# A change to a kernel

A Trainium2 kernel in Tile for eight cores. Each change is traced through the code before it is run; then its result is given, and at the end why.

## The inputs

From the reference program:

~~~python
D_MODEL = 2048
BATCH = 1
SEQ = 256
DEPTH = 1
MEM_LEN = 256
CHUNK = 64
EPS = 1e-6
GLA_HEADS = 4
GLA_DK = D_MODEL // 16
GLA_DV = D_MODEL // 8
GLA_QK = GLA_HEADS * GLA_DK
GLA_V = GLA_HEADS * GLA_DV
GLA_RANK = 16
GLA_TAU = 16.0
GDN_HEADS = 8
GDN_DK = D_MODEL // 16
GDN_DV = D_MODEL // 16
GDN_QK = GDN_HEADS * GDN_DK
GDN_V = GDN_HEADS * GDN_DV
CONV_W = 4
XA_HEADS = 4
XA_DH = D_MODEL // 8
XA_W = XA_HEADS * XA_DH
N_BRANCH = 3
D_FF = ((8 * D_MODEL // 3 + 255) // 256) * 256
IN_SIZES = (GLA_QK, GLA_QK, GLA_V, GLA_RANK, GLA_V,
            2 * GDN_QK + GDN_V, GDN_HEADS, GDN_HEADS, GDN_V,
            XA_W, N_BRANCH * D_MODEL)
W_IN_COLS = sum(IN_SIZES)
kernel_name = "hybrid_gla_gdn_memxattn_macaron"
~~~

The reference program's inputs, by name, type and shape, before any split over the cores:

~~~text
x: bfloat16 [1, 256, 2048]
mem: bfloat16 [1, 256, 2048]
n_ffn1_pre: bfloat16 [1, 2048]
w_ffn1_gu: bfloat16 [1, 2048, 11264]
w_ffn1_down: bfloat16 [1, 5632, 2048]
n_ffn1_post: bfloat16 [1, 2048]
n_mix_pre: bfloat16 [1, 2048]
w_in: bfloat16 [1, 2048, 14368]
gla_w_lr2: bfloat16 [1, 16, 512]
gla_b_lr: bfloat16 [1, 512]
gla_norm: bfloat16 [1, 256]
gdn_conv: bfloat16 [1, 4, 3072]
gdn_a_log: bfloat16 [1, 8]
gdn_dt_bias: bfloat16 [1, 8]
gdn_norm: bfloat16 [1, 128]
mem_norm: bfloat16 [1, 2048]
w_mem_kv: bfloat16 [1, 2048, 2048]
w_up_gla: bfloat16 [1, 1024, 2048]
w_up_gdn: bfloat16 [1, 1024, 2048]
w_up_xa: bfloat16 [1, 1024, 2048]
w_out: bfloat16 [1, 2048, 2048]
n_mix_post: bfloat16 [1, 2048]
n_ffn2_pre: bfloat16 [1, 2048]
w_ffn2_gu: bfloat16 [1, 2048, 11264]
w_ffn2_down: bfloat16 [1, 5632, 2048]
n_ffn2_post: bfloat16 [1, 2048]
~~~

## The kernel

This version passes the check below. Parts that the changes do not touch are left out, as marked.

~~~python
import ml_dtypes
import numpy as np
import concourse.bass as bass
from concourse import mybir
BF = mybir.dt.bfloat16
F32 = mybir.dt.float32
OP = mybir.AluOpType
AF = mybir.ActivationFunctionType
AX = mybir.AxisListType
GROUPS = [list(range(8))]
D = 2048
EPS = 1e-6
# ... lines 13 to 28 left out
def _constants():
    i = np.arange(128)
    j, f = i[:, None], i[None, :]
    eye = (j == f)
# ... lines 33 to 36 left out
    mats = [
        eye,
# ... lines 39 to 46 left out
        (j % 16) == (np.arange(240)[None, :] - 112),
    ]
    return np.concatenate([np.asarray(m, np.float32) for m in mats], axis=1).astype(ml_dtypes.bfloat16)
def kernel(tc, ins, outs):
# ... lines 51 to 63 stand in the diff
        def __getattr__(self, op):
            f = getattr(self.eng, op)
            def call(*a, **k):
                o = k["out"] if "out" in k else a[0]
                return issue(self.name, self.fixed + self.rate * size(o), lambda: f(*a, **k))
            return call
    PE = nc.tensor
    DVE = Engine("DVE", nc.vector, 0.07, 0.0009)
    ACT = Engine("ACT", nc.scalar, 0.12, 0.00085)
    def tt(o, a, b, op, eng=None):
        return (eng or DVE).tensor_tensor(out=o, in0=a, in1=b, op=op)
    def ts(o, a, s1, s2, op0, op1=None, eng=None):
        if op1 is None:
            return (eng or DVE).tensor_scalar(out=o, in0=a, scalar1=s1, scalar2=None, op0=op0)
        return (eng or DVE).tensor_scalar(out=o, in0=a, scalar1=s1, scalar2=s2, op0=op0, op1=op1)
    def stt(o, a, s, b, op0, op1):
        return DVE.scalar_tensor_tensor(out=o, in0=a, scalar=s, in1=b, op0=op0, op1=op1)
    tab = {"load": None, "acts": []}
    def order(after, before):
        tc.add_manual_dep(
            after.ins, before.ins.name,
# ... lines 85 to 91 left out
    def act(o, a, f, **kw):
        def go():
            r = nc.scalar.activation(out=o, in_=a, func=f, **kw)
            if f in (AF.Exp, AF.Ln, AF.Silu):
                order(r, tab["load"])
                tab["acts"].append(r)
            return r
        return issue("ACT", (0.22 if "accum_out" in kw else 0.12) + 0.00085 * size(o), go)
    def mm(o, l, r, start=True, stop=True):
        return issue("PE", max(0.21 if r.dtype == F32 else 0.03, size(r) * 0.000514 * (4 if r.dtype == F32 else 1)),
                     lambda: PE.matmul(o, lhsT=l, rhs=r, start=start, stop=stop))
    def transpose(o, a, e):
        return issue("PE", max(0.03, size(o) * 0.000514), lambda: PE.transpose(o, a, e))
# ... lines 105 to 120 left out
    pools = [
        tc.sbuf_pool(name="sb", bufs=1),
        tc.psum_pool(name="ps", bufs=1),
    ]
    sb = pools[0].__enter__()
    psp = pools[1].__enter__()
    def T(name, shape, dt=BF, tag=None, **kw):
        return sb.tile(shape, dt, name=name, tag=tag or name, **kw)
    turn = {}
    def bank(shape, dt, which):
# ... lines 131 to 133 left out
        return psp.tile(shape, dt, name="ps", tag="b%d" % b)
    def acc(shape, dt=F32, which="01"):
        return bank(shape, dt, which)
    def small(shape, dt=F32, which="67"):
        return bank(shape, dt, which)
    order_pe = tc.manual_schedule(engines={mybir.EngineType.PE, mybir.EngineType.Activation, mybir.EngineType.DVE})
# ... lines 140 to 146 stand in the diff
    loads, landed = [], {"n": 0, "t": 1.5}
    def arrive(name):
        while name not in done:
            what, cost, slot = loads[landed["n"]]
            landed["n"] += 1
            landed["t"] = max([landed["t"]] + [done[m] for m in slot if m in done]) + cost
            done[what] = landed["t"] + 0.5
        return done[name]
    def wdma(o, i, cost=None, name=None, slot=()):
        d = SP.dma_start(out=o, in_=i)
        n = int(np.prod(o.shape)) * 2 * (1 if cost is None else cost)
        if pace["on"]:
            left = pace["on"] - n
            for e, m in reversed(wd):
                if left < m:
                    tc.add_manual_dep(
                        d.ins, e.ins.name,
# ... lines 164 to 167 left out
        wd.append((d, n))
        if name is not None:
            loads.append((name, n / 0.31e6, slot))
        return d
# ... lines 172 to 179 stand in the diff
        for t in range(2):
            wdma(xt[t][:, c * 512:(c + 1) * 512], ins["x"][0, t * 128:(t + 1) * 128, c * 512:(c + 1) * 512])
    NC_ = 9 * 128 + 240
    cst = T("cst", [128, NC_])
    cdram = nc.inline_tensor(_constants(), name="cmats")
    nc.scalar.dma_start(out=cst[:, 0:128], in_=cdram[:, 0:128])
    vrow = T("vrow", [32, 128])
# ... lines 187 to 211 stand in the diff
            if before is not None:
                before(kt)
            wdma(wgu[kt // 4][:, kt % 4], w[0, kt * 128:(kt + 1) * 128, :].rearrange("p (g c) -> p g c", g=2)[:, :, bass.ds(ps_ * FC, FC)],
                 None, "%s%d" % (name, kt), (("pd1", "pd1", "pr1", "pr1")[kt // 4],))
        return wgu
    wgu = load_gu(ins["w_ffn1_gu"], "wgu", load_x)
    def load_dn(w, name):
        t = [T("%s%d" % (name, n), [128, 2, D], tag="N%d" % n) for n in (0, 2, 1)]
        for k in (0, 1, 2, 3, 4, 5):
            r = 64 if k == 5 else 128
            wdma(t[k // 2][0:r, k % 2, :], w[0, k * 128:k * 128 + r, :], None, name + str(k), ("gu%d" % (0, 2, 1)[k // 2],))
        return lambda k: t[k // 2][:, k % 2, :]
    wdn = load_dn(ins["w_ffn1_down"], "wdn")
    pace["on"] = WINDOW
    loads.clear()
    memt = [None, None]
    eye, upper, ones = (cst[:, 128 * n:128 * n + 128] for n in range(3))
# ... lines 229 to 234 left out
    transpose(pt[:, 0:32], vrow[:], eye[0:32, 0:32])
# ... lines 236 to 238 left out
    xw = T("xw", [128, 16, 256], tag="A8")
    def transposed(g, dst, src, gains, which="67"):
        p = small([128, 4, 256], BF, which)
        for d in range(4):
# ... lines 243 to 254 stand in the diff
        for t in range(2):
            for c in range(4):
                if (c % 2 == 1) != (eng == "ACT"):
                    continue
                j = junk[:, c % 2 * 512:c % 2 * 512 + 512]
                x = src[t][:, c * 512:(c + 1) * 512]
                if eng == "ACT":
                    act(j, x, AF.Square, accum_out=part[:, t, c:c + 1])
                else:
                    DVE.tensor_tensor_reduce(out=j, in0=x, in1=x, scale=1.0, scalar=0.0, op0=OP.mult, op1=OP.add,
                                             accum_out=part[:, t, c:c + 1])
        yield
    parts = {}
    def row_stats(name, row, which):
        col = T(name + "c", [128, 2], F32)
        DVE.tensor_reduce(out=col[:], in_=parts[name][:], axis=AX.X, op=OP.add)
        rsqrt(col[:], col[:], scale=1.0 / D)
        cb = [T("cb%d" % t, [128, 128], F32) for t in range(2)]
        for t in range(2):
            ts(cb[t][:], onesf, col[:, t:t + 1], None, OP.mult)
        yield 1
        p = small([128, 256], F32, which)
        for t in range(2):
            mm(p[:, t * 128:(t + 1) * 128], cb[t][:], eyef)
# ... lines 279 to 289 stand in the diff
            self.acc = [bank([128, 2, n], F32, "%d" % m) for m in range(5)] + [None]
            self.rhs, self.t0, self.n, self.tail, self.wtail = rhs, t0, n, tail, None
        def step(self, m, kt):
            for g in range(2 if m < 5 else 1):
                w = wg(kt, m, g) if m < 5 else self.wtail(kt)
                mm(self.acc[m][:, g, :], w, self.rhs(kt), start=kt == 0 and g == 0,
# ... lines 296 to 300 left out
        def last(self, kts, rB=None):
            for m in (0, 1, 5, 2, 3, 4):
                if m == 5:
                    self.acc[5] = bank([128, 1, self.n], F32, self.tail)
# ... lines 305 to 309 left out
        def gate(self, m, c, rB):
            n = c.stop - c.start
            o = slice(self.t0 + c.start, self.t0 + c.stop)
            g = T("gs", [128, 256], F32, bufs=2)[:, 0:n]
            u = T("us", [128, 256], BF, tag="sq", bufs=2)[:, 0:n] if rB is not None and m < 5 else None
            r = 128 if m < 5 else 64
            pg = self.acc[m][:, 0, c]
            if rB is not None:
                tt(g, pg, rB[:, o], OP.mult)
                act(g[0:r], g[0:r], AF.Silu)
                if m < 5:
                    tt(u, self.acc[m][:, 1, c], rB[:, o], OP.mult)
            else:
                sigmoid(g[0:r], pg[0:r], [r, n], tmp=g[0:r])
                tt(g[0:r], g[0:r], pg[0:r], OP.mult)
            if m == 5:
                up = g[64:128] if rB is not None else pg[64:128]
                tt(actT[0][0:64, m, o], g[0:64], up, OP.mult)
            else:
                tt(actT[0][:, m, o], g, u if rB is not None else self.acc[m][:, 1, c], OP.mult)
    def down(h, wk, banks):
        ps = [bank([128, 512], F32, b) for b in banks]
        for k in (0, 1, 5, 2, 3, 4):
            r = 64 if k == 5 else 128
            for b in range(4):
                mm(ps[b][:], actT[0][0:r, k, h * 128:(h + 1) * 128], wk(k)[0:r, b * 512:(b + 1) * 512],
                   start=k == 0, stop=k == 4)
                if k == 4:
                    copy_out(h, b, ps[b])
            yield
        mark("dn%dc" % h)
        swap(h)
    def down_blocks(h, wk, banks):
        for b in range(4):
            p = bank([128, 512], F32, banks)
            for k in (0, 1, 2, 3, 4, 5):
                r = 64 if k == 5 else 128
                mm(p[:], actT[0][0:r, k, h * 128:(h + 1) * 128], wk(k)[0:r, b * 512:(b + 1) * 512], start=k == 0, stop=k == 5)
# ... lines 348 to 351 left out
    free_at = {"PE": 0.0, "DVE": 1.3, "ACT": 1.3, "X": 0.0}
    def hop(a, b):
        if a == b:
            return {"PE": 0.0, "ACT": 0.15}.get(a, 0.06)
        return 0.27 if b == "PE" else 0.2 if a == "PE" else 0.14
    class Task:
        def __init__(self, name, gen, need=(), loose=False):
            self.bonus = 0.4 if name in ("p0", "p1", "q0", "q1", "f0", "f1") else 0.2 if name in ("m0", "m1", "a0", "d0") else 0.0
            self.name, self.gen, self.need, self.loose = name, gen, need, loose
            self.buf, self.last, self.eng, self.pe, self.over = [], 0.0, "PE", 0.0, False
        def fetch(self):
            while not self.buf and not self.over:
# ... lines 364 to 367 left out
                self.last = max([self.last] + [done[n] for n in self.need])
                self.need = ()
                rec["buf"] = self.buf
                try:
                    w = next(self.gen)
                    if isinstance(w, tuple):
                        self.buf.append(("need", 0.0, w))
                    elif w:
                        self.buf.append(("join", 0.0, None))
                except StopIteration:
                    self.over = True
                    self.buf.append(("end", 0.0, None))
                rec["buf"] = None
            while self.buf and self.buf[0][0] in ("join", "need", "at"):
                k, _, w = self.buf.pop(0)
                if k == "need":
                    self.need = w
                elif k == "at":
                    self.pe = max(self.pe, arrive(w))
                    if not self.loose:
                        self.last = max(self.last, arrive(w))
                elif self.loose:
                    self.pe = max(self.pe, self.last + 0.27)
                if not self.buf:
                    return self.fetch()
# ... lines 393 to 399 stand in the diff
            if self.loose and e == "PE":
                t = self.pe
            return t if e == "X" else max(t, free_at[e])
# ... lines 403 to 408 stand in the diff
            if e == "mark":
                done[fn] = self.last
                return True
            fn()
            self.last, self.eng = t + cost, e
            if e == "PE":
                self.pe = self.last
            if e != "X":
                free_at[e] = self.last
            return True
    class Fill:
        bonus = 0.0
        def __init__(self, name, *parts):
            self.name, self.gen, self.main, self.over = name, seq(*parts), [], False
            self.pe, self.ends, self.npe, self.accs, self.gate = 0.0, [0.0], 0, [0], None
            self.side = Side(self)
        def fetch(self):
            pass
        def pull(self):
            w, sd = self.gate, self.side
# ... lines 429 to 432 left out
            elif isinstance(w, str):
                back = 1 if w == "acc" else 3
                self.main.append(("bar", 0, self.accs[-back] if len(self.accs) >= back else 0))
                self.accs.append(sd.total)
            elif w:
                self.main.append(("bar", 0, sd.total))
            rec["buf"] = raw = []
# ... lines 440 to 443 left out
            rec["buf"] = None
            for e in raw:
                if e[0] in ("PE", "at"):
                    self.main.append(e)
                    self.npe += e[0] == "PE"
                else:
                    sd.buf.append(e + (self.npe,))
                    sd.total += 1
            return True
        def start(self):
            while True:
# ... lines 455 to 459 left out
                if e == "PE":
                    return max(self.pe, free_at["PE"])
                if e == "at":
                    self.pe = max(self.pe, arrive(w))
                elif self.side.count < w:
                    return 1e9
                else:
                    self.pe = max(self.pe, self.side.times[w] + 0.27)
                self.main.pop(0)
        def emit(self):
            t = self.start()
            _, cost, fn = self.main.pop(0)
            fn()
            self.pe = free_at["PE"] = t + cost
            self.ends.append(self.pe)
# ... lines 475 to 477 left out
    class Side:
        bonus = 0.0
        def __init__(self, fill):
            self.name, self.fill, self.buf, self.count, self.total, self.last, self.eng = fill.name, fill, [], 0, 0, 0.0, None
            self.times, self.landed = [0.0], 0.0
        def fetch(self):
            pass
        def start(self):
# ... lines 486 to 491 stand in the diff
            if e == "X":
                return t
            return max(self.last + hop(self.eng, e), self.fill.ends[n] + 0.2, free_at[e])
        def emit(self):
            t = self.start()
            e, cost, fn, _ = self.buf.pop(0)
            self.count += 1
            if e == "mark":
                done[fn] = t
            else:
                fn()
# ... lines 503 to 510 stand in the diff
            return self.fill.finished() and not self.buf
    def schedule(tasks):
        while tasks:
            for t in tasks:
                t.fetch()
            tasks = [t for t in tasks if isinstance(t, Task) or not t.finished()]
# ... lines 517 to 521 left out
            t = tasks[next(n for n, w in enumerate(when) if w <= first + 0.01)]
            if not t.emit():
                tasks.remove(t)
    def mark(name):
        if rec["buf"] is not None:
            rec["buf"].append(("mark", 0.0, name))
    def after(name):
        if rec["buf"] is not None:
            rec["buf"].append(("at", 0.0, name))
    def seq(*parts):
        for name, gen, need in parts:
            if need:
                yield tuple(need)
            yield from gen
            mark(name)
# ... lines 537 to 544 left out
    def exchange(dst, src, mode, pat, h, cost=3.3):
        def go():
            with tc.collective(replica_groups=GROUPS, shared_outs=[dst], sems=1, stream="s%d" % h) as cc:
                (r,) = cc.sems
                inc = cc.remote_dma_broadcast_einops(dst, src, remote_sem=r, **{mode: pat})
                cc.wait_inc(r, inc, acquire=[dst])
# ... lines 551 to 560 stand in the diff
    uu = [[T("u%d_%d" % (s, h), [128, 8, 256], tag="u%d" % h) for h in range(2)] for s in range(2)]
    def u_k(u, kt):
        return u[:].rearrange("p r (b g t) -> p r b g t", b=2, g=8)[:, :, kt % 2, kt // 2, :]
    def sumsq(st, col, src, between=None):
        sq = T("sq", [128, 256], BF, bufs=2)
        ss = T("ss", [128, 1], F32, bufs=4)
# ... lines 567 to 570 left out
        r = T("rr", [128, 1], F32, bufs=4)
        rsqrt(r[:], st[:, col:col + 1])
        return r
    def post(h, wpost, res, hnew, p, st, late=None):
# ... lines 575 to 580 left out
        yw = T("yw", [128, 256], F32, bufs=2)
        r = sumsq(st, 0, y, lambda: tt(yw[:], y, wpost, OP.mult))
        stt(hnew, yw[:], r[:], res, OP.mult, OP.add)
        yield
    def prenorm(h, hcur, wpre, dst, st, which):
        hw = T("yw", [128, 256], F32, bufs=2)
        r = sumsq(st, 1, hcur, lambda: tt(hw[:], hcur, wpre, OP.mult))
        ub = T("sq", [128, 256], BF, bufs=2)
# ... lines 589 to 591 left out
        for b in range(2):
            transpose(pt[:, b * 128:(b + 1) * 128], ub[:, b * 128:(b + 1) * 128], eye)
        DVE.tensor_copy(usnd[h][:], pt[:])
        exchange(dst[:], usnd[h][:], "repeat", "R p f -> S p R f", h)
    def post_pre(h, wpost, res, hnew, wpre, dst, which, stat):
        p = bank([128, 258], F32, which)
        st = bank([128, 2], F32, stat) if stat else p[:, 256:258]
        yield from post(h, wpost, res, hnew[:], p, st)
        yield 1.6
        yield from prenorm(h, hnew[:], wpre, dst, st, which)
    h1 = [T("h1_%d" % h, [128, 256], F32) for h in range(2)]
    h2 = [T("h2_%d" % h, [128, 256], F32) for h in range(2)]
    gu = Gu(lambda kt: xw[:, kt, :], 0, 256, "5")
    for kt in range(9):
        if kt in (0, 1, 3, 5):
            transposed((kt + 1) // 2, xw, xt, pre1)
        gu.outer((kt,))
    f32c = T("f32c", [128, 4, 128], F32)
    DVE.tensor_copy(f32c[:, 0, :], eye)
    DVE.tensor_copy(f32c[:, 1:3, :].rearrange("p a b -> p (a b)"), cst[:, 128:384])
    DVE.tensor_copy(f32c[:, 3, :], cst[:, 1024:1152])
    eyef, upperf, onesf, meanf = (f32c[:, n, :] for n in range(4))
    junkx = T("junk", [128, 1024], BF, tag="wup0")
    for e in ("ACT", "DVE"):
        for _ in squares(xt, "rx", junkx, e):
            pass
# ... lines 618 to 625 stand in the diff
    p2 = small([128, 128], BF)
    transpose(p2[:, 0:16], v2[:], eye[0:16, 0:16])
    v2c = T("v2c", [128, 16], F32)
    DVE.tensor_copy(v2c[:], p2[:, 0:16])
    blr, glan, gdnn = v2c[:, 12:13], v2c[:, 13:14], v2c[:, 14:15]
    ts(v2c[:, 13:15], v2c[:, 13:15], SQ, None, OP.mult)
    dg = T("dg", [128, 12, 128])
    for n in range(12):
# ... lines 634 to 640 stand in the diff
    step(dn, 6)
    wmem = T("wmem", [128, 16, 256], tag="M")
    memt = [T("memt%d" % t, [128, D], tag="xt%d" % t) for t in range(2)]
    for t in range(2):
        wdma(memt[t][:], ins["mem"][0, t * 128:(t + 1) * 128, :])
    for k in range(0, 16, 8):
        wdma(wmem[:, k:k + 8, :], ins["w_mem_kv"][0].rearrange("(k p) c -> p k c", p=128)[:, k:k + 8, :])
# ... lines 648 to 672 stand in the diff
    mv = T("mv", [128, 2, 256])
    def mem_ready():
        DVE.tensor_copy(mkT[:].rearrange("p b m -> p (b m)"), kvall[:, bass.ds(pv // 2, 1), :].rearrange("p a f -> p (a f)"))
        DVE.tensor_copy(mvT[:].rearrange("p b m -> p (b m)"), kvall[:, bass.ds(pv // 2 + 4, 1), :].rearrange("p a f -> p (a f)"))
        p = small([128, 2, 256], BF, "3")
        for b in range(2):
            for m in range(2):
                transpose(p[:, m, b * 128:(b + 1) * 128], mvT[:, b, m * 128:(m + 1) * 128], eye)
        DVE.tensor_copy(mv[:], p[:])
        yield
    win = ins["w_in"][0].rearrange("(k p) c -> p k c", p=128)
    def wcols(t, j, off, n, name):
        for k in range(0, 16, 4):
            wdma(t[:, j, k:k + 4, :], win[:, k:k + 4, bass.ds(off, n)], 256 // n, name if k == 0 else name + str(k))
        return t[:, j]
    hs = ps_ // 2
# ... lines 689 to 692 left out
    w_dk = wcols(pr[0], 0, ps_ * 128 + 4112, 128, "dk")
    w_dq = wcols(pr[0], 1, ps_ * 128 + 3088, 128, "dq")
    w_dv = wcols(pr[1], 0, ps_ * 128 + 5136, 128, "dv")
    w_lk = wcols(pr[1], 1, hs * 128 + 512, 128, "lk")
    w_lq = wcols(pr[2], 0, hs * 128, 128, "lq")
    w_lv = wcols(T("w_lv", [128, 1, 16, 256], tag="g3"), 0, hs * 256 + 1024, 256, "lv")
    w_xq = wcols(T("w_xq", [128, 1, 16, 256]), 0, hs * 256 + 7200, 256, "xq")
    w_z = wcols(pr[2], 1, ps_ * 128 + 6176, 128, "z")
    w_r = wcols(T("w_r", [128, 1, 16, 128]), 0, ps_ * 128 + 2064, 128, "r")
    wgate = [wcols(T("wgate%d" % b, [128, 1, 16, 256], tag="N%d" % b), 0, ps_ * 256 + 8224 + 2048 * b, 256, "gate%d" % b)
             for b in (0, 2, 1)]
    ea = T("ea", [128, 1], F32)
    act(ea[:], gsc[:, 0:1], AF.Exp)
    xr = T("xr", [128, 3, 3 + 256])
    DVE.memset(xr[:, :, 0:3], 0.0)
# ... lines 708 to 711 left out
    def W(name, shape, dt=F32, bufs=1, tag=None):
        return WW(0, name, shape, dt, bufs, tag)
    scr = [T("scr%d" % n, [128, w], BF, tag=t) for n, (t, w) in enumerate((("snd1", 2048), ("rcv1", 2048), ("A8", 4096)))]
    free = [[t, 0, w] for t, w in zip(scr, (2048, 2048, 2560))]
# ... lines 716 to 725 left out
    def carve(shape, dt):
        n = int(np.prod(shape[1:]))
        words = n * (2 if dt is F32 else 1)
        f = next(f for f in free if f[1] + words <= f[2])
# ... lines 730 to 736 left out
    def WW(h, name, shape, dt=F32, bufs=1, tag=None):
        if h == 0:
            return T(name, shape, dt, bufs=bufs, tag=tag)
# ... lines 740 to 745 left out
        if len(ring[1]) < bufs:
            ring[1].append(carve(shape, dt))
        ring[0] += 1
        return ring[1][(ring[0] - 1) % bufs]
    def bh(ap, n):
        return ap.unsqueeze(1).broadcast_to([128, n, ap.shape[1]])
# ... lines 752 to 761 left out
    class Half:
# ... lines 763 to 766 left out
        def feat(self, name, w, o, c0=0, n=128):
            for kt in range(16):
                if kt % 4 == 0:
                    after(name + (str(kt) if kt and name != "sm" else ""))
# ... lines 771 to 777 stand in the diff
        smf = W("smf", [32, 128], F32)
# ... lines 779 to 802 stand in the diff
        yield from s.feat("lq", w_lq, p[:, 0, :])
        s.lqk = W("lqk", [128, 2, 128], BF, bufs=2)
        ACT.copy(s.lqk[:], p[:])
        yield "acc"
        p = acc([128, 2, 128])
        for b in range(2):
            yield from s.feat("lv", w_lv, p[:, b, :], 128 * b)
# ... lines 810 to 827 stand in the diff
                if kt % 4 == 0:
                    after("xq" + (str(kt) if kt else ""))
                mm(p[:, b, :], w_xq[:, kt, b * 128:(b + 1) * 128],
                   u_k(us, kt), start=kt == 0, stop=kt == 15)
                if kt % 4 == 3:
# ... lines 833 to 838 stand in the diff
        yield from s.feat("z", w_z, p[:, 0, :])
        yield from s.feat("r", w_r, p[:, 1, :])
        e = W("zre", [128, 2, 128], BF)
        sigmoid(e[:], p[:], [128, 2, 128], tmp=sgf())
        s.zz = W("zz", [128, 2, 128], BF, bufs=2)
        stt(s.zz[:, 0, :], p[:, 0, :], gdnn, e[:, 0, :], OP.mult, OP.mult)
        stt(s.zz[:, 1, :], p[:, 1, :], glan, e[:, 1, :], OP.mult, OP.mult)
    def gates(h, s):
        s.sg = {}
        for n, b in enumerate((0, 2, 1)):
            yield "acc"
            p = acc([128, 2, 128])
# ... lines 851 to 857 left out
            g = W("sg%d" % b, [128, 2, 128], BF, bufs=2)
            sigmoid(g[:], p[:], [128, 2, 128], tmp=sgf())
            s.sg[b] = g
            if h == 1:
                mark("gu%d" % b)
    def sgf():
        return T("sgf", [128, 2, 128], F32, bufs=2, tag="gs")[:]
    def dec(h, s):
        W = lambda *a, **k: WW(h, *a, **k)
        sm = lambda shape, dt=F32: bank(shape, dt, ("45", "67")[h])
        yield 0.7
        ba = W("ba", [128, 2])
        DVE.tensor_copy(ba[:].unsqueeze(2), s.smt[:, 16:32].rearrange("p (b a) -> p b a", b=2)[:, :, bass.ds(pv, 1)])
        s.bet = bet = W("bet", [128, 1])
        l = W("gl1", [128, 1])
        act(l[:], ba[:, 1:2], AF.Abs, bias=dtc[:])
        act(l[:], l[:], AF.Exp, scale=-1.0)
        act(l[:], l[:], AF.Ln, bias=1.0)
        mx = W("gmx", [128, 1])
        ts(mx[:], ba[:, 1:2], dtc[:], 0.0, OP.add, OP.max)
        gn = W("gn", [128, 1])
        stt(gn[:], l[:], mx[:], ea[:], OP.add, OP.mult)
        gb = W("gb", [128, 2, 128])
        ts(gb[:, 0, :], onesf, gn[:], None, OP.mult)
        sigmoid(bet[:], ba[:, 0:1], [128, 1], W)
        ts(gb[:, 1, :], onesf, bet[:], None, OP.mult)
        yield 2.6
        pg = sm([128, 3, 128])
        mm(pg[:, 0, :], gb[:, 0, :], upperf)
        mm(pg[:, 2, 0:1], upperf, gn[:])
        mm(pg[:, 1, :], gb[:, 1, :], eyef)
        s.G = G = W("Gcol", [128, 2])
        DVE.tensor_copy(G[:, 0:1], pg[:, 2, 0:1])
        ts(G[:, 1:2], pg[:, 0, 127:128], -1.0, None, OP.mult)
        Xf = W("Xf", [128, 384], tag="sgt")[:, 0:256].rearrange("p (a b) -> p a b", a=2)
        s.X = X = W("X", [128, 2, 128], BF)
        ts(Xf[:, 0, :], pg[:, 0, :], G[:, 0:1], 0.0, OP.subtract, OP.max)
        ts(Xf[:, 1, :], pg[:, 0, :], G[:, 0:1], 0.0, OP.subtract, OP.min)
        act(X[:, 0, :], Xf[:, 0, :], AF.Exp, scale=-1.0)
        act(X[:, 1, :], Xf[:, 1, :], AF.Exp)
        tt(X[:, 0, :], X[:, 0, :], upper, OP.mult)
        tt(X[:, 1, :], X[:, 1, :], nb16l, OP.mult)
        s.Xb = Xb = W("Xb", [128, 128], BF)
        tt(Xb[:], X[:, 0, :], pg[:, 1, :], OP.mult)
        if h == 1:
            s.eg = eg = W("eg", [128, 128], BF)
            act(eg[:], pg[:, 0, :], AF.Exp, scale=-1.0)
    def gdn(h, s):
        W = lambda *a, **k: WW(h, *a, **k)
# ... lines 907 to 910 left out
        for n in (1, 0, 2):
            for w in range(4):
                x = xr[:, n, h * 128 + w:h * 128 + w + 128]
# ... lines 914 to 921 left out
        tt(sil[:], cps[:], e[:], OP.mult)
# ... lines 923 to 927 left out
        rs = W("crs", [128, 2, 128], BF)
        rsqrt(rs[:], p[:], tmp=W("rtmp", [128, 384], tag="sgt")[:, 0:256].rearrange("p (a b) -> p a b", a=2))
        qk = W("qk", [128, 2, 128], BF)
        tt(qk[:], sil[:, 0:2, :], rs[:], OP.mult)
        qT, kT = qk[:, 0, :], qk[:, 1, :]
        yield 1.3
        pk = sm([128, 2, 128])
        mm(pk[:], kT, qk[:])
# ... lines 936 to 938 left out
        tt(ar[:], pk[:, 1, :], Xb[:], OP.mult)
        L = W("L", [128, 5, 128], BF)
        stt(L[:, 0, :], pk[:, 1, :], bet[:], X[:, 1, :], OP.mult, OP.mult)
        tt(L[:, 1:5, :], bh(ar[:], 4), mstack, OP.mult)
        TT = W("TT0", [128, 2, 128], BF, bufs=4, tag="TT")
        tt(TT[:], L[:, 0:2, :], bh(eye, 2), OP.add)
        at = W("at", [128, 128], BF)
        tt(at[:], pk[:, 0, :], X[:, 0, :], OP.mult)
        def update(TT, P, n):
# ... lines 948 to 951 left out
            T2 = W("TT%d" % n, [128, 2, 128], BF, bufs=4, tag="TT")
            tt(T2[:], TT[:], pu[:], OP.add)
            return T2
        if h == 0:
            yield 0.7
            pkt = sm([128, 128], BF)
            transpose(pkt[:], kT, eye)
            ACT.copy(kt_[:], pkt[:])
        cur = L[:, 0:2, :]
        for n in range(3):
# ... lines 962 to 967 left out
            P = W("P%d" % n, [128, 2, 128], BF, bufs=2, tag="PP")
            ACT.copy(P[:, 0:w, :], pp[:, 0:w, :])
            TT = yield from update(TT, P, n + 1)
            cur = P
        for n in range(3):
            yield 0.7
            px = sm([128, 128])
            mm(px[:], L[:, 2 + n, :], TT[:, 0, :])
            Xm = W("Xm%d" % n, [128, 128], BF, bufs=2, tag="Xm")
            ACT.copy(Xm[:], px[:])
# ... lines 978 to 986 left out
        R = W("R", [128, 128], BF)
# ... lines 988 to 1031 left out
    def gla(h, s):
# ... lines 1033 to 1044 left out
        DVE.tensor_tensor_scan(out=P[:], data0=onesf, data1=l[:], initial=0.0, op0=OP.mult, op1=OP.add)
# ... lines 1046 to 1064 left out
        at = W("lat", [128, 128], BF)
# ... lines 1066 to 1071 left out
        else:
# ... lines 1073 to 1077 left out
            pk = sm([128, 128], BF)
# ... lines 1079 to 1104 left out
    def xa(h, s):
# ... lines 1106 to 1111 left out
        DVE.tensor_reduce(out=mx[:, 0:1], in_=pS[:], axis=AX.X, op=OP.max)
# ... lines 1113 to 1116 left out
        DVE.reciprocal(out=ri[:], in_=mx[:, 1:2])
# ... lines 1118 to 1130 left out
        ACT.copy(opay[h][:, 256:384].rearrange("p (b t) -> p b t", b=2), po[:])
    wup = {}
    for b, (k, tag) in ((0, ("w_up_gla", "wup0")), (2, ("w_up_xa", "wup2")), (1, ("w_up_gdn", "wup1"))):
        t = T("wup%d" % b, [128, 8, 256], tag=tag)
        for k0 in (0, 4):
            wdma(t[:, k0:k0 + 4, :], ins[k][0].rearrange("(k p) c -> p k c", p=128)[:, k0:k0 + 4, :], None, "up%d%d" % (b, k0))
        wup[b] = t
    wout = T("wout", [128, 2, D], tag="M")
    for k in range(2):
        for c in (0, 1024):
            wdma(wout[:, k, c:c + 1024], ins["w_out"][0, k * 128:(k + 1) * 128, c:c + 1024], None, "out%d%d" % (k, c))
    wgu = load_gu(ins["w_ffn2_gu"], "wgv")
    wdn2 = load_dn(ins["w_ffn2_down"], "wdo")
    hv = [Half(0), Half(1)]
    snd2 = [T("sndb%d" % h, [128, D], tag="snd%d" % h) for h in range(2)]
    rcv2 = [T("rcvb%d" % h, [128, D], tag="rcv%d" % h) for h in range(2)]
    def gather(h):
        exchange(oall[h][:], opay[h][:], "repeat", "R p f -> S p R f", h, 4.2)
        yield
    def mix(h, s):
        mixT = T("mixT", [128, 2, 128])
        m = []
        for b in (0, 2, 1):
            yield "acc"
            p = acc([128, 2, 128], F32, "67" if h else "45")
# ... lines 1156 to 1164 left out
            tt(t[:], p[:], s.sg[b][:], OP.mult)
            m.append(t)
            if b == 2:
                tt(m[0][:], m[0][:], t[:], OP.add)
        tt(mixT[:], m[0][:], m[2][:], OP.add)
# ... lines 1170 to 1172 left out
        for b in range(4):
            yield "acc4" if h else "acc"
# ... lines 1175 to 1178 left out
        mark("mc%d" % h)
# ... lines 1180 to 1182 left out
    class Gu2:
        def __init__(self, h):
            self.h, self.u = h, uu[1][h]
            self.acc = [bank([128, 4, 128], F32, b) for b in "014"]
        def step(self, m, kt, lastkt):
            p = self.acc[m // 2]
# ... lines 1189 to 1192 left out
        def gate(self, j):
            p, h = self.acc[j], self.h
            o = slice(h * 128, h * 128 + 128)
            n = 2 if j < 2 else 1
            g = T("gs", [128, 2, 128], F32, bufs=2)
# ... lines 1198 to 1200 left out
            else:
                sigmoid(g[:], pv_[:, 0], None, tmp=g[:])
                tt(g[:], g[:], pv_[:, 0], OP.mult)
            if n == 2:
                tt(actT[0][:, 2 * j:2 * j + 2, o], g[:], pv_[:, 1], OP.mult)
            else:
                tt(actT[0][:, 4, o], g[:, 0, :], p[:, 1, :], OP.mult)
                tt(actT[0][0:64, 5, o], g[0:64, 1, :], p[64:128, 2, :], OP.mult)
    def ffn2(h):
        g = Gu2(h)
        for kt in range(12):
# ... lines 1212 to 1216 left out
        if h == 0:
            actT[0] = T("actT2", [128, 6, 256], tag="actT")
# ... lines 1219 to 1222 left out
        for j in range(3):
# ... lines 1224 to 1227 left out
            else:
                for kt in range(12, 16):
                    g.step(4, kt, 15)
                yield ("pk",)
# ... lines 1232 to 1234 left out
            mark("ga%d%d" % (j, h))
# ... lines 1236 to 1239 left out
        ps = [bank([128, 512], F32, b) for b in "2367"]
        for bs in ((0, 1), (2, 3)) if h == 1 else ((0, 1, 2, 3),):
            for j in range(3):
                yield from wait_gate(h, j)
                for k in (2 * j, 2 * j + 1):
                    after("wdo%d" % k)
                    r = 64 if k == 5 else 128
                    for b in bs:
                        mm(ps[b][:], actT[0][0:r, k, h * 128:(h + 1) * 128], wdn2(k)[0:r, b * 512:(b + 1) * 512],
                           start=k == 0, stop=k == 5)
                        if k == 5:
                            copy_out(h, b, ps[b])
                    yield
            if h == 1:
                c = slice(bs[0] * 512, bs[0] * 512 + 1024)
                exchange(rcv[h][:, c], snd[h][:, c], "rearrange", "R (S a) f -> S (R a) f", bs[0] // 2 + 1)
                if bs[0] == 0:
                    mark("F1a")
        if h == 0:
            swap(h)
    def pack():
        wtl = T("wtl2", [128, 16, 2, 64], tag="w_r")
        late["tail"] = lambda kt: wtl[:, kt].rearrange("p g c -> p (g c)")
        for g in range(4):
            after("wgv%d" % (4 * g + 3))
            DVE.tensor_copy(wtl[:, 4 * g:4 * g + 4], wgu[g][:, :, :, 640:704])
# ... lines 1266 to 1268 left out
    def finish(h):
        ho = T("ho", [128, 256], BF, tag="usnd%d" % h)
        yield from post(h, post2, h2[h][:], ho[:], bank([128, 256], F32, "5"), bank([128, 2], F32, "20"[h]), "F1" if h else None)
        def store():
            SP.dma_start(out=out[0, h * 128:(h + 1) * 128, :], in_=fin[h][:].rearrange("p r f -> p (r f)"))
# ... lines 1274 to 1284 stand in the diff
    dn1 = Fill("dn1", ("dn1", down(1, wdn, "1234"), ()))
    kvf = Fill("kv", ("kv", mem_kv(), ()))
    m0 = Fill("m0", ("m0", mix(0, hv[0]), ("o0", "ga0")))
    m1 = Fill("m1", ("m1", mix(1, hv[1]), ("o1", "ga1", "m0")))
    m0.bonus = m0.side.bonus = m1.bonus = 0.2
    schedule([
        Task("f0", finish(0), ("F0", "q1")),
        Task("f1", finish(1), ("F1a", "f0")),
        Task("p0", post_pre(0, post1, xo[:, 0, :], h1[0], premix, uu[0][0], "6", "0"), ("dn0",)),
# ... lines 1294 to 1301 stand in the diff
        fill.side, fill2.side,
        Task("o0", gather(0), ("d0", "l0", "x0")),
        Task("o1", gather(1), ("d1", "l1", "x1")),
        Task("pk", pack(), ("q0", "pr1")),
        Task("mr", mem_ready(), ("kv", "p1")),
        Task("a1", dec(1, hv[1]), ("ps1", "kvc")),
# ... lines 1308 to 1316 stand in the diff
        p.__exit__(None, None, None)
~~~

## The check

Each version is built for the chip and then run in the instruction-level simulator with its race detector on. The run must end, and the outputs must be finite and agree with the reference within bounds. A version can fail by a data race, a semaphore race, a deadlock, NaN or inf, wrong values, a read of memory that it has not written, or a refusal by the build. The simulator fills memory that was never written with NaN and refuses most reads of bytes that still belong to an earlier tile. Tile gives a tile its slot at its first write; tiles of one tag take their slots in the order in which the code first writes them, while other ready work may be reordered; a deadlock over slots is found when the kernel is built.

## Change 1, to the kernel above

~~~diff
--- before.py
+++ after.py
@@ -51,13 +51,13 @@
     nc = tc.nc
     out = outs[0]
     POOL, SP = nc.gpsimd, nc.sync
-    rec = {"buf": None}
+    rec = {"buf": None, "free": False}
     def size(ap):
         return int(np.prod(ap.shape[1:]))
     def issue(eng, cost, fn):
         if rec["buf"] is None:
             return fn()
-        rec["buf"].append((eng, cost, fn))
+        rec["buf"].append((eng + "*" if rec["free"] and eng != "PE" else eng, cost, fn))
     class Engine:
         def __init__(self, name, eng, fixed, rate):
             self.name, self.eng, self.fixed, self.rate = name, eng, fixed, rate
@@ -140,7 +140,6 @@
     order_pe.__enter__()
     epsc = T("epsc", [128, 1], F32)
     DVE.memset(epsc[:], EPS)
-    cp = POOL.partition_id()
     ps_ = SP.partition_id()
     pv = nc.vector.partition_id()
     wd, pace = [], {"on": None}
@@ -172,8 +171,10 @@
     table("natural_log_exp_and_others")
     xt = [T("xt%d" % t, [128, D]) for t in range(2)]
     def load_x(kt):
-        if kt == 3:
+        if kt == 7:
             wdma(cst[:, 128:], cdram[:, 128:])
+        if kt == 12:
+            small_loads()
         if kt not in (0, 1, 3, 5):
             return
         c = (kt + 1) // 2
@@ -187,25 +188,26 @@
     for n, k in enumerate(("n_ffn1_pre", "mem_norm")):
         nc.scalar.dma_start(out=vrow[n * 16:(n + 1) * 16, :], in_=ins[k][0, :].rearrange("(r c) -> r c", c=128))
     gbc = T("gbc", [128, 5, 256])
-    for n, k in enumerate(("n_ffn1_post", "n_mix_pre", "n_mix_post", "n_ffn2_pre", "n_ffn2_post")):
-        POOL.dma_start(out=gbc[:, n, :], in_=ins[k][0, :].rearrange("(g o i) -> g o i", g=8, o=1).broadcast_to([8, 16, 256]))
     post1, premix, postmix, pre2, post2 = (gbc[:, n, :] for n in range(5))
-    hg, eh = cp // 2, cp % 2
     xo = T("xo", [128, 2, 256])
-    for h in range(2):
-        POOL.dma_start(out=xo[:, h, :], in_=ins["x"][0, bass.ds(cp * 16 + h * 128, 16), :].rearrange("a (g i) -> g a i", g=8))
     v2 = T("v2", [16, 128])
     DVE.memset(v2[:], 0.0)
-    for s in range(3):
-        POOL.dma_start(out=v2[4 * s:4 * s + 4, :], in_=ins["gdn_conv"][0, :, bass.ds(cp * 128 + s * 1024, 128)])
-    POOL.dma_start(out=v2[12:13, :], in_=ins["gla_b_lr"][0:1, bass.ds(hg * 128, 128)])
-    POOL.dma_start(out=v2[13:14, :], in_=ins["gla_norm"][0:1, bass.ds(eh * 128, 128)])
-    POOL.dma_start(out=v2[14:15, :], in_=ins["gdn_norm"][0:1, :])
     wlr2 = T("wlr2", [16, 128])
-    POOL.dma_start(out=wlr2[:], in_=ins["gla_w_lr2"][0, :, bass.ds(hg * 128, 128)])
     gsc = T("gsc", [128, 2])
-    POOL.dma_start(out=gsc[:, 0:1], in_=ins["gdn_a_log"][0, bass.ds(cp, 1)].partition_broadcast(128))
-    POOL.dma_start(out=gsc[:, 1:2], in_=ins["gdn_dt_bias"][0, bass.ds(cp, 1)].partition_broadcast(128))
+    hg, eh = ps_ // 2, ps_ % 2
+    def small_loads():
+        for s in range(3):
+            SP.dma_start(out=v2[4 * s:4 * s + 4, :], in_=ins["gdn_conv"][0, :, bass.ds(ps_ * 128 + s * 1024, 128)])
+        SP.dma_start(out=v2[12:13, :], in_=ins["gla_b_lr"][0:1, bass.ds(hg * 128, 128)])
+        SP.dma_start(out=v2[13:14, :], in_=ins["gla_norm"][0:1, bass.ds(eh * 128, 128)])
+        SP.dma_start(out=v2[14:15, :], in_=ins["gdn_norm"][0:1, :])
+        SP.dma_start(out=gsc[:, 0:1], in_=ins["gdn_a_log"][0, bass.ds(ps_, 1)].partition_broadcast(128))
+        SP.dma_start(out=gsc[:, 1:2], in_=ins["gdn_dt_bias"][0, bass.ds(ps_, 1)].partition_broadcast(128))
+        for n, k in enumerate(("n_ffn1_post", "n_mix_pre", "n_mix_post", "n_ffn2_pre", "n_ffn2_post")):
+            SP.dma_start(out=gbc[:, n, :], in_=ins[k][0, :].rearrange("(g o i) -> g o i", g=8, o=1).broadcast_to([8, 16, 256]))
+        for h in range(2):
+            SP.dma_start(out=xo[:, h, :], in_=ins["x"][0, bass.ds(ps_ * 16 + h * 128, 16), :].rearrange("a (g i) -> g a i", g=8))
+        SP.dma_start(out=wlr2[:], in_=ins["gla_w_lr2"][0, :, bass.ds(hg * 128, 128)])
     def load_gu(w, name, before=None):
         wgu = [T("%s%d" % (name, g), [128, 4, 2, FC], tag="g%d" % g) for g in range(4)]
         for kt in range(16):
@@ -243,12 +245,14 @@
             k = 4 * g + d
             for t in range(2):
                 transpose(p[:, d, t * 128:(t + 1) * 128], src[t][:, k * 128:(k + 1) * 128], eye)
+        rec["free"] = True
         for d in range(4):
             k = 4 * g + d
             if d % 2 == 0:
                 ts(dst[:, k, :], p[:, d, :], gains[:, k:k + 1], None, OP.mult)
             else:
                 act(dst[:, k, :], p[:, d, :], AF.Copy, scale=gains[:, k:k + 1])
+        rec["free"] = False
     def squares(src, name, junk, eng):
         part = parts.setdefault(name, None) or T(name + "p", [128, 2, 4], F32)
         parts[name] = part
@@ -279,11 +283,9 @@
         DVE.tensor_copy(row[:], p[:])
     def wg(kt, m, g):
         return wgu[kt // 4][:, kt % 4, g, m * 128:(m + 1) * 128]
-    def pack_tail(name):
-        wtl = T(name, [128, 16, 2, 64], tag="w_r")
-        for g in range(4):
+    def pack_tail(wtl, gs):
+        for g in gs:
             DVE.tensor_copy(wtl[:, 4 * g:4 * g + 4], wgu[g][:, :, :, 640:704])
-        return lambda kt: wtl[:, kt].rearrange("p g c -> p (g c)")
     actT = [T("actT", [128, 6, 256])]
     class Gu:
         def __init__(self, rhs, t0, n, tail):
@@ -393,7 +395,7 @@
         def start(self):
             if not self.buf:
                 return 1e9
-            e = self.buf[0][0]
+            e = self.buf[0][0].rstrip("*")
             if e in ("end", "mark"):
                 return self.last
             t = self.last + hop(self.eng, e)
@@ -403,6 +405,7 @@
         def emit(self):
             t = self.start()
             e, cost, fn = self.buf.pop(0)
+            e = e.rstrip("*")
             if e == "end":
                 done[self.name] = self.last
                 return False
@@ -486,6 +489,8 @@
             if not self.buf or len(self.fill.ends) <= self.buf[0][3]:
                 return 1e9
             e, _, _, n = self.buf[0]
+            if e[-1] == "*":
+                return max(self.fill.ends[n] + 0.2, free_at[e[:-1]])
             t = max(self.last, self.fill.ends[n])
             if e == "mark":
                 return max(t, self.landed)
@@ -503,8 +508,9 @@
                 if e == "X":
                     self.landed = t + cost
                 else:
-                    self.last, self.eng = t + cost, e
-                    free_at[e] = self.last
+                    e = e.rstrip("*")
+                    self.last, self.eng = max(self.last, t + cost), e
+                    free_at[e] = t + cost
             self.times.append(self.last)
             return True
         def finished(self):
@@ -551,10 +557,12 @@
         issue("X", cost, go)
     def copy_out(h, b, p):
         o = snd[h][:, b * 512:(b + 1) * 512]
+        rec["free"] = True
         if b % 2 == 0:
             DVE.tensor_copy(o, p[:])
         else:
             ACT.copy(o, p[:])
+        rec["free"] = False
     def swap(h):
         exchange(rcv[h][:], snd[h][:], "rearrange", "R (S a) f -> S (R a) f", h)
     usnd = [T("usnd%d" % h, [128, 256]) for h in range(2)]
@@ -618,8 +626,11 @@
     rB = T("rxr", [128, 256], F32, tag="rowst")
     rst = row_stats("rx", rB, "67")
     next(rst)
+    wtl = T("wtl", [128, 16, 2, 64], tag="w_r")
+    pack_tail(wtl, (0, 1))
     gu.outer(range(9, 12))
     run(rst)
+    pack_tail(wtl, (2, 3))
     table("silu_and_others")
     for g in (post1, post2):
         ts(g, g, 0.5, None, OP.mult)
@@ -634,7 +645,7 @@
         ts(dg[:, n, :], eye, v2c[:, n:n + 1], None, OP.mult)
     dtc = T("dtc", [128, 1], F32)
     DVE.tensor_copy(dtc[:], gsc[:, 1:2])
-    gu.wtail = pack_tail("wtl")
+    gu.wtail = lambda kt: wtl[:, kt].rearrange("p g c -> p (g c)")
     run(gu.last(range(12, 16), rB))
     table("natural_log_exp_and_others")
     dn = down(0, wdn, "5670")
@@ -648,25 +659,26 @@
     memw = T("memw", [128, 16, 256], tag="A8")
     run(dn)
     kv = T("kv", [128, 2, 256])
-    junkm = memw[:, 8:16, :].rearrange("p a b -> p (a b)")
+    junkm = T("junkm", [128, 1024], BF, tag="w_xq")
+    rM = T("rmr", [128, 256], F32, tag="rowst")
     def mem_kv():
-        rM = T("rmr", [128, 256], F32, tag="rowst")
         for g in range(4):
             yield "acc"
             transposed(g, memw, memt, gmem, "57")
-        yield ("sqA", "sqD")
-        yield from row_stats("rm", rM, "7")
-        mark("kvt")
-        yield ("pd0",)
+        ps = []
         for b in range(2):
-            p = acc([128, 256], F32, "76")
+            yield "acc"
+            p = acc([128, 256], F32, "57")
             for kt in range(16):
                 mm(p[:], wmem[:, kt, b * 128:(b + 1) * 128], memw[:, kt, :], start=kt == 0, stop=kt == 15)
                 if kt % 4 == 3:
                     yield
-            tt(kv[:, b, :], p[:], rM[:], OP.mult)
+            ps.append(p)
+        yield ("rs",)
+        for b in range(2):
+            tt(kv[:, b, :], ps[b][:], rM[:], OP.mult)
         mark("kvc")
-        exchange(kvall[:], kv[:].rearrange("p b m -> p (b m)"), "repeat", "R p f -> S p R f", 2, 7.0)
+        exchange(kvall[:], kv[:].rearrange("p b m -> p (b m)"), "repeat", "R p f -> S p R f", 2, 6.0)
     kvall = T("kvall", [128, 8, 512], tag="A8")
     mkT = T("mkT", [128, 2, 256])
     mvT = T("mvT", [128, 2, 256])
@@ -771,7 +783,7 @@
                 mm(o, w[:, kt, c0:c0 + n], self.ut(kt), start=kt == 0, stop=kt == 15)
                 if kt % 4 == 3:
                     yield
-    def proj_sm(h, s):
+    def proj_gdn(h, s):
         yield "acc"
         p = acc([32, 128])
         yield from s.feat("sm", wsm, p[:], 0, 32)
@@ -779,24 +791,22 @@
         ACT.copy(smf[:], p[:])
         s.lrT = W("lrT", [16, 128], BF, bufs=2)
         DVE.tensor_copy(s.lrT[:], p[0:16, :])
-        yield "acc"
-        p = acc([128, 128])
-        yield from s.feat("dk", w_dk, p[:])
-        pk = p
-        yield "acc"
-        yield 1
-        p = acc([128, 32])
-        transpose(p[:], smf[:], eyef[0:32, 0:32])
-        ACT.copy(xr[:, 1, 3 + h * 128:3 + (h + 1) * 128], pk[:])
-        s.smt = W("smt", [128, 32], F32, bufs=2)
-        DVE.tensor_copy(s.smt[:], p[:])
-    def proj_gdn(h, s):
-        for n, nm, w in ((0, "dq", w_dq), (2, "dv", w_dv)):
+        for n, nm, w in ((1, "dk", w_dk), (0, "dq", w_dq), (2, "dv", w_dv)):
             yield "acc"
             p = acc([128, 128])
             yield from s.feat(nm, w, p[:])
             ACT.copy(xr[:, n, 3 + h * 128:3 + (h + 1) * 128], p[:])
+            if n == 0:
+                yield "acc"
+                p = acc([128, 32])
+                transpose(p[:], smf[:], eyef[0:32, 0:32])
+                s.smt = W("smt", [128, 32], F32, bufs=2)
+                DVE.tensor_copy(s.smt[:], p[:])
+                mark("ps%d" % h)
     def proj_gla(h, s):
+        us = T("usel", [128, 4, 256], BF, tag="actT")
+        DVE.tensor_copy(us[:].rearrange("p r f -> p (r f)"),
+                        s.u[:, bass.ds((pv % 2) * 4, 4), :].rearrange("p r f -> p (r f)"))
         yield "acc"
         p = acc([128, 2, 128])
         yield from s.feat("lk", w_lk, p[:, 1, :])
@@ -810,18 +820,6 @@
         lvT = W("lvT", [128, 2, 128], BF)
         ACT.copy(lvT[:], p[:])
         yield "acc"
-        yield 1
-        p = acc([128, 256], BF)
-        for b in range(2):
-            transpose(p[:, b * 128:(b + 1) * 128], lvT[:, b, :], eye)
-        s.lv = W("lv", [128, 256], BF, bufs=2)
-        ACT.copy(s.lv[:], p[:])
-    def proj_xa(h, s):
-        us = T("usel", [128, 4, 256], BF, tag="actT")
-        DVE.tensor_copy(us[:].rearrange("p r f -> p (r f)"),
-                        s.u[:, bass.ds((pv % 2) * 4, 4), :].rearrange("p r f -> p (r f)"))
-        yield "acc"
-        yield 1
         p = acc([128, 2, 64])
         for b in range(2):
             for kt in range(16):
@@ -833,6 +831,13 @@
                     yield
         s.xq = W("xq", [128, 2, 64], BF, bufs=2)
         ACT.copy(s.xq[:], p[:])
+        mark("px%d" % h)
+        yield "acc"
+        p = acc([128, 256], BF)
+        for b in range(2):
+            transpose(p[:, b * 128:(b + 1) * 128], lvT[:, b, :], eye)
+        s.lv = W("lv", [128, 256], BF, bufs=2)
+        ACT.copy(s.lv[:], p[:])
     def proj_z(h, s):
         yield "acc"
         p = acc([128, 2, 128])
@@ -1274,11 +1279,10 @@
         exchange(fin[h][:], ho[:].rearrange_multi_partition("(g a) i -> g a i", g=8), "repeat", "R g a i -> S (R a) g i", h)
         issue("X", 0.0, store)
     done["dn0"] = 3.4
-    fill = Fill("fill", ("ps0", proj_sm(0, hv[0]), ("p0", "dn1c")), ("pd0", proj_gdn(0, hv[0]), ()),
-                ("ps1", proj_sm(1, hv[1]), ("p1",)), ("pd1", proj_gdn(1, hv[1]), ()),
-                ("pl0", proj_gla(0, hv[0]), ()), ("px0", proj_xa(0, hv[0]), ()), ("pz0", proj_z(0, hv[0]), ()),
+    fill = Fill("fill", ("pd0", proj_gdn(0, hv[0]), ("p0", "dn1c")), ("pd1", proj_gdn(1, hv[1]), ("p1",)),
+                ("pl0", proj_gla(0, hv[0]), ()), ("pz0", proj_z(0, hv[0]), ()),
                 ("ga0", gates(0, hv[0]), ()),
-                ("pl1", proj_gla(1, hv[1]), ()), ("px1", proj_xa(1, hv[1]), ()), ("pz1", proj_z(1, hv[1]), ()),
+                ("pl1", proj_gla(1, hv[1]), ()), ("pz1", proj_z(1, hv[1]), ()),
                 ("pr1", iter(()), ()),
                 ("ga1", gates(1, hv[1]), ()))
     fill2 = Fill("fill2", ("F0", ffn2(0), ("q0", "ga1")), ("F1", ffn2(1), ("q1",)))
@@ -1294,8 +1298,12 @@
         Task("p1", post_pre(1, post1, xo[:, 1, :], h1[1], premix, uu[0][1], "2", "3"), ("dn1",)),
         Task("q0", post_pre(0, postmix, h1[0][:], h2[0], pre2, uu[1][0], "4", "5"), ("m0",)),
         Task("q1", post_pre(1, postmix, h1[1][:], h2[1], pre2, uu[1][1], "5", None), ("m1", "q0")),
+        kvf.side, kvf,
+        Task("sqA", squares(memt, "rm", junkm, "ACT"), ()),
+        Task("sqD", squares(memt, "rm", junkm, "DVE"), ()),
+        Task("rs", row_stats("rm", rM, "6"), ("sqA", "sqD", "p0")),
         dn1.side, dn1, m0.side, m0, m1.side, m1,
-        Task("a0", dec(0, hv[0]), ("ps0", "kvt")),
+        Task("a0", dec(0, hv[0]), ("ps0", "kvc")),
         Task("d0", gdn(0, hv[0]), ("pd0", "a0")),
         Task("l0", gla(0, hv[0]), ("pl0", "mr")),
         Task("x0", xa(0, hv[0]), ("px0", "mr")),
@@ -1308,9 +1316,7 @@
         Task("d1", gdn(1, hv[1]), ("pd1", "a1", "mr")),
         Task("l1", gla(1, hv[1]), ("pl1", "l0")),
         Task("x1", xa(1, hv[1]), ("px1", "x0")),
-        Task("sqA", squares(memt, "rm", junkm, "ACT"), ()),
-        Task("sqD", squares(memt, "rm", junkm, "DVE"), ()),
-        kvf.side, kvf, fill2, fill,
+        fill2, fill,
     ])
     order_pe.__exit__(None, None, None)
     for p in reversed(pools):
~~~

### Trace

1. The hunks, in order.
- `rec` gains `"free"`, and `issue` tags non-PE entries with `*`.
- `cp` goes.
- The `cst[:, 128:]` load moves from kt 3 to kt 7; `small_loads()` is called at kt 12.
- Small loads (`gbc`, `xo`, `v2`, `wlr2`, `gsc`) move from POOL to SP, indexed by `ps_`.
- `transposed` and `copy_out` set the free flag.
- `pack_tail` takes `wtl` (tag `w_r`) and a list of groups.
- `Task` and `Side` strip `*`; `Side.start` drops its own chain for such entries.
- `pack_tail` is called in two parts around `gu.outer(range(9, 12))`.
- `junkm` becomes its own tile `[128, 1024]`, tag `w_xq`; `rM` (tag `rowst`) moves out of `mem_kv`; `mem_kv` holds two accumulators in banks 5 and 7 and waits for `rs`.
- Projections are merged: `proj_sm` into `proj_gdn`, `proj_xa` into `proj_gla`; `usel` keeps tag `actT`.
- The task list gets `rs` (bank 6), moves `kvf`, `sqA`, `sqD` forward, and makes `a0` need `kvc`.

2. Free flag. Does a starred entry break a consumer? `Task.start` and `Task.emit` strip it, and `Side.emit` strips it before indexing `free_at`. `Fill.pull` tests only `("PE", "at")`, and PE is never starred. `mark` appends directly without a star. The flag alters only the modelled time used to pick emission order. Neither flagged region contains a yield, so the flag cannot leak. Closed.

3. Small loads. Who writes `gbc`, `xo`, `v2`, `gsc`, `wlr2` before the first read? `load_gu(ins["w_ffn1_gu"], "wgu", load_x)` calls `before(kt)` for kt 0 to 15, so `small_loads()` is traced once at kt 12. The first printed reads, `ts(g, g, 0.5, ...)` on `post1` and `transpose(p2[:, 0:16], v2[:], ...)`, stand later. `v2` has its memset before the DMAs. The function's definition and its tiles precede the call. `cst[:, 128:]` at kt 7 is likewise before `f32c` in the code. Closed.

4. `wtl`. Both `pack_tail` calls write it before `w_r = wcols(T("w_r", ...))` in code order, so in tag `w_r` it is first and the weight second. Its last reads are in `gu.last(range(12, 16), rB)`, emitted directly. Groups 0 to 3 give kt 0 to 15, all covered before `wtail` is used. Closed.

5. PSUM in `mem_kv`. With the rotation of `"57"`, four `transposed` tiles and two accumulators take two banks, 5,7,5,7,5,7 or the reverse. Each accumulator has its own bank, so one `start` cannot clear the other's bits; the Trainium skill's PSUM page puts that clearing at one whole bank. They stay live until `rs`, whose bank is 6. `p0` uses 6 and 0 and finishes before `rs`; `a0`, which draws its one tile from the rotation `"45"`, needs `kvc`. No ring appears here.

6. `rM`, tag `rowst`. `rB` is written first and read last in `gu.last`. `rM` is first written by the `rs` task's `DVE.tensor_copy(row[:], p[:])`, much later. Closed.

7. Merged projections. `ps0`, `px0` and their h=1 forms are now marks inside generators: `mark("ps%d" % h)` follows the `smt` copy, and `mark("px%d" % h)` follows the `s.xq` copy. `usel` is written after `dn1c`, so `actT`'s readers are already emitted. Its second instance is written after the first one's matmuls. No tile is missing a writer.

8. `junkm`, tag `w_xq`. Which tile of that tag is first written first? The pool is `bufs=1`, so the tag has one slot. `junkm = T("junkm", [128, 1024], BF, tag="w_xq")` only names it. Its writers are the `act(j, x, AF.Square, ...)` and `DVE.tensor_tensor_reduce(out=j, ...)` of `squares(memt, "rm", junkm, ...)`. These run only inside `schedule([...])` at the end, as tasks `sqA` and `sqD`.
Meanwhile `w_xq = wcols(T("w_xq", [128, 1, 16, 256]), 0, ..., "xq")` stands in the kernel body between. `wcols` calls `wdma`, and `wdma` calls `SP.dma_start(out=o, in_=i)` at once; SP is the bare `nc.sync`, not recorded by `issue`. It makes four DMAs, k = 0, 4, 8, 12.
So the weight's first write precedes `junkm`'s in the code. The slot goes at the first write, so `w_xq` has it, and `junkm` waits until every accessor of `w_xq` is finished.

9. When is `w_xq` finished? Its readers are `mm(p[:, b, :], w_xq[:, kt, ...], u_k(us, kt), ...)` in `proj_gla`, for h=0 and h=1. For h=1 that is inside `"pl1"` of `fill`, after `pd0`, `pd1`, `pl0`, `pz0`, `ga0`; `fill` itself needs `p0` and `dn1c`, and `pd1` needs `p1`.
Could `sqA` be emitted after them? It has `need=()`, so its model time starts near ACT's `free_at` of 1.3, and its entries are not gated by `fill`. The scheduler picks by earliest start, while `pl1` waits for `p0`, `p1` and five projections. `sqA`'s first Square is emitted far earlier.

10. The ring. `order_pe = tc.manual_schedule(engines={PE, Activation, DVE})` fixes ACT, DVE and PE to emission order. First trip of `sqA`: t=0, c=1, write into `junk[:, 512:1024]`, which needs the slot. ACT holds there; DVE holds at `sqD`'s t=0, c=0 write. Behind them stand the copies for `dn1` (`ACT.copy(o, p[:])`, `DVE.tensor_copy`) and the norm work of `p1`. Without those, `uu[0][1]` is never exchanged, and `pd1` and `pl1` on PE cannot run. The last `w_xq` read therefore waits on ACT and DVE, which wait on the release after that read.
Is there a way out through `rs`? It needs `sqA` and `sqD`, and `kv` needs `rs`, so that path only lengthens the ring. The earlier form put `junkm` in `memw[:, 8:16, :]`, which shared no slot with a preloaded weight. The contrast with `junkx`, tag `wup0`, also fits: its squares are emitted in the body before the `wup0` DMA.

11. Weighing. The free flag, the SP loads, the banks and the merged projections all close. The slot order in tag `w_xq` does not: the preloaded weight holds the only slot until its h=1 read, and that read depends on engines parked at `junkm`'s first write. This holds on every schedule the printed lines allow, and a cycle over slots is found when the kernel is built. The forecast is a deadlock.

Verdict before the run: it deadlocks (chance of passing: 8 in 100).

### Result

The version deadlocked.

~~~text
concourse.bass_interp.DeadlockException: Deadlock detected!
Tile kvall_581 (needed by I-915, InstRemoteDMABroadcastHostgenTriggerAnt from kernel.py::553) is waiting for a slot of tag 'A8' of pool 'sb' (bufs=1); all of that tag's slots are held by memw_572.
Tile ps_787 (needed by I-788, InstMatmult from kernel.py::102) is waiting for a slot of tag 'b5' of pool 'ps' (bufs=1); all of that tag's slots are held by ps_737.
Tile junkm_579 (needed by I-756, InstActivation from kernel.py::94) is waiting for a slot of tag 'w_xq' of pool 'sb' (bufs=1); all of that tag's slots are held by w_xq_616.
Tile wgate0_630 (needed by I-631, InstDMACopy from kernel.py::155) is waiting for a slot of tag 'N0' of pool 'sb' (bufs=1); all of that tag's slots are held by wdn0_167.
If the tiles on a line above must be live at the same time, raise bufs= for their tag or give some of them another tag.
Core 0, ins I-632, InstDMACopy from kernel.py::155 deadlocked waiting for instruction I-631, InstDMACopy from kernel.py::155 to start in instruction I-632
Core 0, ins I-633, InstDMACopy from kernel.py::155 deadlocked waiting for instruction I-632, InstDMACopy from kernel.py::155 to start in instruction I-633
Core 0, ins I-639, InstDMACopy from kernel.py::155 deadlocked waiting for instruction I-634, InstDMACopy from kernels/t
~~~

## Trying a fix

Steps 8 to 10 found this fault. junkm_579, first written by I-756, an InstActivation, waits for tag w_xq (bufs=1), which w_xq_616 holds. The b5, N0 and A8 lines likely follow from stopped engines. The repair needs junk slots that nothing preloads; mkT and mvT are first written after rs and fit exactly.

~~~diff
--- before.py
+++ after.py
@@ -261,5 +261,5 @@
                 if (c % 2 == 1) != (eng == "ACT"):
                     continue
-                j = junk[:, c % 2 * 512:c % 2 * 512 + 512]
+                j = junk
                 x = src[t][:, c * 512:(c + 1) * 512]
                 if eng == "ACT":
@@ -622,5 +622,5 @@
     junkx = T("junk", [128, 1024], BF, tag="wup0")
     for e in ("ACT", "DVE"):
-        for _ in squares(xt, "rx", junkx, e):
+        for _ in squares(xt, "rx", junkx[:, 512:1024] if e == "ACT" else junkx[:, 0:512], e):
             pass
     rB = T("rxr", [128, 256], F32, tag="rowst")
@@ -660,5 +660,6 @@
     run(dn)
     kv = T("kv", [128, 2, 256])
-    junkm = T("junkm", [128, 1024], BF, tag="w_xq")
+    junka = T("junka", [128, 512], BF, tag="mkT")
+    junkd = T("junkd", [128, 512], BF, tag="mvT")
     rM = T("rmr", [128, 256], F32, tag="rowst")
     def mem_kv():
@@ -1300,6 +1301,6 @@
         Task("q1", post_pre(1, postmix, h1[1][:], h2[1], pre2, uu[1][1], "5", None), ("m1", "q0")),
         kvf.side, kvf,
-        Task("sqA", squares(memt, "rm", junkm, "ACT"), ()),
-        Task("sqD", squares(memt, "rm", junkm, "DVE"), ()),
+        Task("sqA", squares(memt, "rm", junka[:], "ACT"), ()),
+        Task("sqD", squares(memt, "rm", junkd[:], "DVE"), ()),
         Task("rs", row_stats("rm", rM, "6"), ("sqA", "sqD", "p0")),
         dn1.side, dn1, m0.side, m0, m1.side, m1,
~~~

Each junk tile has 512 bf16 elements, the size of mkT and mvT, so no space is added. Task mr needs kv, kv needs rs, and rs needs sqA and sqD, so junk is written first and its slot falls free. The remaining risk is a fault that the deadlock hid: the first matmul group in mem_kv waits only for side work before the last transposed group, so its reads of memw[:, 12:16] rest on the emission order. That order probably holds. Chance of passing: 77 in 100.

The patched version passed the check.

The run confirms that the slot cycle is gone and that no later fault stops the check, though the patched version was not run on a chip. It does not show that every emission order keeps the `memw[:, 12:16]` reads behind their writes. The patch cures the fault. It gives up no part of the change, since `mr` already follows both square tasks through `rs` and `kv`. A tag of its own for `junkm` would also break the ring, if 2 KiB per partition is free.

## Why change 1 failed

Naming a tile takes no slot; its first write does. In a pool with `bufs=1` the tile written first keeps the slot until its last access, and under `manual_schedule`, on an engine that it lists, whatever stands behind a blocked write on the same engine waits with it. Before change 1 `junkm` was a view of `memw`, which shares no tag with a preloaded weight.

On a chip. The build stops while the instructions are being ordered, so no program exists and nothing reaches a chip.

The trace in hindsight. Steps 8 to 10 decided it, with the real cause: first write, last reader, fixed engine order. The message does not print that DVE is held at `sqD`, which stays likely. Step 1 is false in "indexed by `ps_`" as applied to `gbc`: that load reads `ins[k][0, :]` with no partition id, and so does the load of `v2[14:15, :]` from `ins["gdn_norm"][0:1, :]`. The claim in step 11 of "every schedule" rests partly on the left-out lines of `schedule`, and the bank rotation in step 5 on the left-out lines of `bank`. The wait for `b5` does not show a bank fault, since the patched version leaves those banks alone and passes.

To carry over. When a tile is given a tag that another tile uses in a one-slot pool, such as scratch on the tag of a preloaded weight, compare the two first writes as emitted, not the lines that name the tiles, and then check whether the holder's last reader depends on work queued behind the waiting write.
